# A change to a kernel

A Trainium2 kernel in raw Bass. Each change is traced through the code before it is run; then its result is given, and at the end why.

## The inputs

From the reference program:

~~~python
D_MODEL = 1024
BATCH = 1
SEQ = 512
DEPTH = 1
D_FF = 2816
FOX_HEADS = 8
FOX_HEAD_DIM = 64
FOX_WIDTH = FOX_HEADS * FOX_HEAD_DIM
Q_BLOCK = 128
GLA_HEADS = 4
GLA_DK = 64
GLA_DV = 128
GLA_KEY_WIDTH = GLA_HEADS * GLA_DK
GLA_VAL_WIDTH = GLA_HEADS * GLA_DV
GLA_GATE_RANK = 16
GLA_TAU = 16.0
GLA_CHUNK = 64
NORM_EPS = 1e-6
IN_SPLITS = [FOX_WIDTH, FOX_WIDTH, FOX_WIDTH, FOX_HEADS,
             GLA_KEY_WIDTH, GLA_KEY_WIDTH, GLA_VAL_WIDTH, GLA_GATE_RANK, GLA_VAL_WIDTH,
             D_MODEL, D_MODEL]
D_IN = sum(IN_SPLITS)
IN_OFFSETS = [sum(IN_SPLITS[:i + 1]) for i in range(len(IN_SPLITS) - 1)]
kernel_name = "hybrid_fox_gla_gated_macaron"
_drawn_inputs = setup_inputs
def setup_inputs(seed: int = 0) -> dict:
    key = jax.random.key(seed)
    ks = jax.random.split(key, 24)
    L = DEPTH
    def w(k, shape, fan_in):
        return jax.random.normal(k, shape, jnp.float32) * fan_in ** -0.5
    def gain(k, n):
        return 1.0 + 0.05 * jax.random.normal(k, (L, n), jnp.float32)
    return {
        "x": jax.random.normal(ks[0], (BATCH, SEQ, D_MODEL), jnp.float32),
        "ffn1_pre_g": gain(ks[1], D_MODEL),
        "ffn1_w_gate": w(ks[2], (L, D_MODEL, D_FF), D_MODEL),
        "ffn1_w_up": w(ks[3], (L, D_MODEL, D_FF), D_MODEL),
        "ffn1_w_down": w(ks[4], (L, D_FF, D_MODEL), D_FF),
        "ffn1_post_g": gain(ks[5], D_MODEL),
        "mix_pre_g": gain(ks[6], D_MODEL),
        "w_in": w(ks[7], (L, D_MODEL, D_IN), D_MODEL),
        "b_forget": 0.1 * jax.random.normal(ks[8], (L, FOX_HEADS), jnp.float32),
        "w_alpha_up": w(ks[9], (L, GLA_GATE_RANK, GLA_KEY_WIDTH), GLA_GATE_RANK),
        "b_alpha": 0.1 * jax.random.normal(ks[10], (L, GLA_KEY_WIDTH), jnp.float32),
        "gla_norm_g": gain(ks[11], GLA_VAL_WIDTH),
        "w_branch_fox": w(ks[12], (L, FOX_WIDTH, D_MODEL), FOX_WIDTH),
        "w_branch_gla": w(ks[13], (L, GLA_VAL_WIDTH, D_MODEL), GLA_VAL_WIDTH),
        "w_out": w(ks[14], (L, D_MODEL, D_MODEL), D_MODEL),
        "mix_post_g": gain(ks[15], D_MODEL),
        "ffn2_pre_g": gain(ks[16], D_MODEL),
        "ffn2_w_gate": w(ks[17], (L, D_MODEL, D_FF), D_MODEL),
        "ffn2_w_up": w(ks[18], (L, D_MODEL, D_FF), D_MODEL),
        "ffn2_w_down": w(ks[19], (L, D_FF, D_MODEL), D_FF),
        "ffn2_post_g": gain(ks[20], D_MODEL),
    }
def setup_inputs(seed=0):
    import zlib
    import numpy as np
    out = dict(_drawn_inputs(seed))
    spreads = {}
    factors = {'ffn2_post_g': 3.743}
    for name, (base, spread) in spreads.items():
        noise = np.random.default_rng([zlib.crc32(name.encode()), seed]).standard_normal(out[name].shape)
        drawn = base * np.exp(spread * noise) if base else spread * noise
        out[name] = __import__('jax').numpy.asarray(drawn.astype(out[name].dtype))
    for name, factor in factors.items():
        out[name] = (out[name] * factor).astype(out[name].dtype)
    return out
~~~

## The kernel

This version passes the check below. Parts that the changes do not touch are left out, as marked.

~~~python
from contextlib import ExitStack
import concourse.bass as bass
from concourse import mybir
F32 = mybir.dt.float32
F32R = mybir.dt.float32r
ACT = mybir.ActivationFunctionType
ALU = mybir.AluOpType
AX = mybir.AxisListType
P = 128
N = 512
D = 1024
FF = 2816
KD, KF, TT = D // P, FF // P, N // P
HALF = D // 2
UNIT = 1024
SLOTS = 4
EPS = 1e-6
FOX_H, FOX_D = 8, 64
GLA_H, GLA_DK, GLA_DV, CHUNK = 4, 64, 128, 64
# ... lines 20 to 25 left out
FFN_UNITS = 2 * KF + KF
U_FFN1 = 0
U_MIX = U_FFN1 + FFN_UNITS
(U_SMALL, U_FV, U_GV, U_FILL, U_GATE, U_OUT, U_FFN2) = [
    U_MIX + x for x in (0, 4, 8, 12, 25, 49, 57)]
INPUT = U_FILL - U_MIX
FIRST = (("k", 0), ("q", 0), ("k", 1))
FILLERS = (("q", 1), ("gq", 0), ("gq", 1), ("gk", 0), ("gk", 1), ("k", 2), ("q", 2), ("k", 3), ("q", 3),
# ... lines 34 to 40 stand in the diff
T_GR = (0, 1, 2, 3)
QS, KH, KL = (0, 1), (2, 4), (3, 5)
def slot(u):
    return u % SLOTS
def arrivals(u):
    return 16 * (u // SLOTS + 1)
A_FFN1, A_OUT, A_FFN2 = 0, KF, KF + KD
TILES = 2
PAIRS = 2
def macaron_layer(nc, h_store, x_t, g1cols, x, w1g, w1u, w1d, g1post, gmpre, w_in, b_forget, w_alpha, b_alpha,
                  gla_g, w_bf, w_bg, w_out, gmpost, g2pre, w2g, w2u, w2d, g2post, out):
    with ExitStack() as ctx:
        def sb(name, shape, dt=F32):
            return ctx.enter_context(nc.sbuf_tensor(name, shape, dt))
        def sem(name):
            return ctx.enter_context(nc.semaphore(name))
# ... lines 57 to 64 stand in the diff
        sb("h_rest", [P, D])
        u_hi = sb("u_hi", [P, KD, N], F32R)
        u_lo = sb("u_lo", [P, KD, N], F32R)
# ... lines 68 to 74 stand in the diff
        xt = arena[:, KF - KD:KF, :]
        scr = sb("scr", [P, 7 * 1024])
        silu = scr[:, 0:1024].rearrange("p (b n) -> p b n", b=2)
        scaled = scr[:, 1024:2048]
        junk = scr[:, 2048:3072]
        normed = scr[:, 3072:5120].rearrange("p (b n) -> p b n", b=2)
        rstd_all = scr[:, 3072:3584]
# ... lines 82 to 87 stand in the diff
        ga = scr[:, 3328:4352].rearrange("p (j n) -> p j n", j=2)
        gb = scr[:, 4352:5376].rearrange("p (j n) -> p j n", j=2)
        small = scr[:, 5376:5888]
        gr_tanh = small
        half_sum = scr[0:FOX_D, 5888:6400]
        pair_sum = scr[:, 6400:6912]
        fsum = scr[:, 0:N]
        w_al = scr[:, N:N + 2 * P]
# ... lines 96 to 98 left out
        part = scr[:, 2048:4096].rearrange("p (b n) -> p b n", b=4)
# ... lines 100 to 126 left out
        bank = ctx.enter_context(nc.psum_tensor("bank", [P, 8, HALF], F32))
# ... lines 128 to 137 left out
        hi_ready, lo_ready, unit_used = sem("hi_ready"), sem("lo_ready"), sem("unit_used")
        a_hi_ready, a_lo_ready = sem("a_hi_ready"), sem("a_lo_ready")
        silu_ready, hidden_ready = sem("silu_ready"), sem("hidden_ready")
# ... lines 141 to 143 left out
        normed_ready, uT_ready, uT_hi, uT_lo = sem("normed_ready"), sem("uT_ready"), sem("uT_hi"), sem("uT_lo")
# ... lines 145 to 148 left out
        gq_out, gk_out, h_kept, h_back = sem("gq_out"), sem("gk_out"), sem("h_kept"), sem("h_back")
# ... lines 150 to 166 left out
        og_raw, og_hi_ready = sem("og_raw"), sem("og_hi_ready")
        og_lo_ready, merged = sem("og_lo_ready"), sem("merged")
        gate_sig, gate_mul = sem("gate_sig"), sem("gate_mul")
# ... lines 170 to 175 stand in the diff
        for j in range(2):
            gla_steps += [("attn", 2 * j), ("attn", 2 * j + 1), ("kv", 2 * j), ("kv", 2 * j + 1),
                          ("o", 2 * j), ("ms", 2 * j), ("o", 2 * j + 1), ("ms", 2 * j + 1)]
        cum = scr[:, 2048:2560]
        def heads_of(p, tile):
            return qk[:, p % 2, tile, :]
        def pt_block(part, s):
            hh, qb = steps[s]
            first, step = (qb + 1, TT + 1) if hh % 2 == 0 else ((TT + 1) * (TT - 1 - qb), TT + 2)
            return pt[:, part, first:first + step * qb + 1:step, :]
        def pt_row(part, hh, kb):
            first = (TT + 1) * kb + kb + 1 if hh % 2 == 0 else (TT + 1) * (TT - 1 - kb)
# ... lines 188 to 220 left out
        def gbank(g):
            return bank[:, B_GLA[g % 2 if g >= 2 else 0], :]
        plain = {}
# ... lines 224 to 229 stand in the diff
        @block.sync
        def _(sp):
            def free(u, i=0):
                sp.wait_ge(lo_ready, i + (u - SLOTS + 1))
            def load(u, src, dst=None, i=0):
                free(u, i)
                dst = raw[:, slot(u), :] if dst is None else dst
                sp.dma_start(dst, src).then_inc(raw_in[slot(u)], 16)
            def tiles(u):
                return raw[:, slot(u), :].rearrange("p (k c) -> p k c", k=KD)
# ... lines 240 to 242 left out
            def ffn_loads(u0, wg, wu, wd, peel):
                with sp.Fori(peel // 4, KF // 2) as i:
                    for j in range(4):
                        w = (wg, wu)[j % 2]
                        load(u0 + j, kmajor(w, bass.ds(i * 2 * P + (j // 2) * P, P)), tiles(u0 + j), i * 4)
                with sp.Fori(0, KF // 4) as i:
                    for j in range(4):
                        load(u0 + 2 * KF + j, wd[bass.ds(i * 4 * P + j * P, P), :], None, i * 4)
                for k in range(KF // 4 * 4, KF):
                    load(u0 + 2 * KF + k, wd[k * P:(k + 1) * P, :])
# ... lines 253 to 255 left out
            first = kmajor(w1g, slice(0, P))
# ... lines 257 to 272 left out
            for u in range(U_MIX + 1, U_GATE):
# ... lines 274 to 281 left out
                else:
                    first, col = (U_FV, C_FV) if u < U_GV else (U_GV, C_GV)
# ... lines 284 to 286 left out
            with sp.Fori(0, KD // 4) as i:
                for m in range(4):
# ... lines 289 to 294 left out
                    sp.dma_start(tiles(u + 2)[:, 0:4, :], kmajor(w_bf, bass.ds(col, P))).then_inc(raw_in[slot(u + 2)], 16)
                    sp.dma_start(tiles(u + 2)[:, 4:8, :], kmajor(w_bg, bass.ds(col, P))).then_inc(second_in[m % 2], 16)
            sp.wait_ge(h_kept, 16)
            sp.wait_ge(pv_done, FOX_H)
            sp.dma_start(h[:, :, :], h_store).then_inc(h_back, 16)
            for k in range(KD):
                if k == 2:
                    free(U_OUT + k)
                    for c, arrived in ((0, raw_in[slot(U_OUT + k)]), (HALF, second_in[0])):
                        sp.dma_start(raw[:, slot(U_OUT + k), c:c + HALF],
# ... lines 305 to 311 stand in the diff
            for c in range(2):
                cols = slice(c * HALF, (c + 1) * HALF)
                sp.wait_ge(h_half, c + 1)
                sp.dma_start(out[(TT - 1) * P:N, cols], h[:, TT - 1, cols]).then_inc(out_done, 16)
            sp.wait_ge(out_done, 16 * (TT + 1))
        @block.scalar
        def _(act):
# ... lines 319 to 325 left out
            def split(u, i=0, per=0, second=None):
                act.wait_ge(raw_in[slot(u)], i * (16 * per // SLOTS) + arrivals(u))
                if second is not None:
                    act.wait_ge(*second)
                if not isinstance(i, int) or u + per * i >= SLOTS:
                    act.wait_ge(unit_used, i * per + (u - SLOTS + 1))
                nc.scalar.activation(w_hi[:, slot(u), :], raw[:, slot(u), :], ACT.Copy).then_inc(hi_ready, 1)
            def split_a(u, tile):
                nc.scalar.activation(a_hi[:, slot(u), :], tile, ACT.Copy).then_inc(a_hi_ready, 1)
# ... lines 335 to 385 left out
            def ffn(u0, layer, a0):
# ... lines 387 to 410 left out
                act.wait_ge(hidden_ready, PAIRS + layer * KF + 4)
                pair(KF // 2 - 1, True)
                ud = u0 + 2 * KF
                with act.Fori(0, 4) as i:
                    for j in range(4):
                        split(ud + j + 4, i, 4)
                        act.wait_ge(hidden_ready, i * 4 + (PAIRS + layer * KF + j + 5))
                        split_a(ud + j + 4, arena[:, bass.ds(i * 4 + (j + 4), 1), :])
                for k in (20, 21):
# ... lines 420 to 425 stand in the diff
                    nc.scalar.activation(u_hi[:, k, :], xt[:, k, :], ACT.Copy, scale=g1[:, k:k + 1]).then_inc(u0_hi, 1)
            act.wait_ge(w0_in, 16)
            nc.scalar.activation(w_hi[:, 0, 0:2 * P], raw[:, 0, 0:2 * P], ACT.Copy).then_inc(w0_hi, 1)
# ... lines 429 to 431 left out
            nc.scalar.activation(w_hi[:, 0, 2 * P:UNIT], raw[:, 0, 2 * P:UNIT], ACT.Copy).then_inc(hi_ready, 1)
            split(1)
# ... lines 434 to 500 left out
            for sl in range(SLOTS_B):
# ... lines 502 to 558 left out
                for g in gla_slots.get(sl, ()):
# ... lines 560 to 564 left out
                    if kind == "attn":
# ... lines 566 to 569 left out
                        src = gbank(g).rearrange("p (t c) -> p t c", t=TT)
# ... lines 571 to 592 left out
            def four_tiles(i, last):
                for m in range(4):
                    for j in range(3):
# ... lines 596 to 606 left out
                        mm = k // 3
                        second = (second_in[mm % 2], i * 32 + 16 * (mm // 2 + 1 + (mm + 1) % 2)) if k % 3 == 2 else None
                        split(v + 4, i, 12, second)
            with act.Fori(0, KD // 4 - 1) as i:
                four_tiles(i, False)
            four_tiles(KD // 4 - 1, True)
            act.wait_ge(merged, TILES + KD)
            for k in range(4, KD):
# ... lines 615 to 621 stand in the diff
            V = nc.vector
            def split(u, i=0, per=0):
                dve.wait_ge(hi_ready, i * per + (u + 1))
                V.tensor_tensor(w_lo[:, slot(u), :], raw[:, slot(u), :], w_hi[:, slot(u), :].bitcast(F32),
                                ALU.subtract).then_inc(lo_ready, 1)
            def split_a(a, u, tile, i=0):
                dve.wait_ge(a_hi_ready, i * 4 + (a + 1))
                V.tensor_tensor(a_lo[:, slot(u), :], tile, a_hi[:, slot(u), :].bitcast(F32),
                                ALU.subtract).then_inc(a_lo_ready, 1)
# ... lines 631 to 639 left out
            def uT_rest(q, t):
                dve.wait_ge(uT_hi, q - TT + 1)
                cols = slice(t * P, (t + 1) * P)
                V.tensor_tensor(u_lo[:, :, cols], uT_psum(t), u_hi[:, :, cols].bitcast(F32),
                                ALU.subtract).then_inc(uT_lo, 1)
            def with_gain(r, t):
                dve.wait_ge(post_ms, r + 1)
                if t == 0:
                    dve.wait_ge(g_post_in, 16 * (r // TT + 1))
                if r >= 1:
                    dve.wait_ge(h_new, r)
                V.tensor_tensor(scaled, y_tile(t), g_post.rearrange("p (b n) -> p b n", b=2), ALU.mult).then_inc(y_scaled, 1)
# ... lines 652 to 659 stand in the diff
                r, q = TT * (b - 1), TT * b
                if b == 3:
                    for t in range(TT - 1):
                        with_gain(r + t, t)
                        add(r + t, t)
                    dve.wait_ge(h_new, r + TT - 1)
                    for c in range(2):
                        cols = slice(c * HALF, (c + 1) * HALF)
                        dve.wait_ge(half_ms, c + 1)
                        V.tensor_tensor(scaled[:, cols], bank[:, 6 + c, :], g_post[:, cols], ALU.mult).then_inc(half_scaled, 1)
                    dve.wait_ge(post_rstd, r + TT)
                    dve.wait_ge(half_scaled, 2)
                    for c in range(2):
                        cols = slice(c * HALF, (c + 1) * HALF)
# ... lines 674 to 696 left out
            def ffn(u0, layer, a0):
# ... lines 698 to 735 left out
                dve.wait_ge(hidden_ready, PAIRS + layer * KF + 4)
                pair(KF // 2 - 1, True)
                ud = u0 + 2 * KF
                with dve.Fori(0, 4) as i:
                    for j in range(4):
                        split(ud + j + 4, i, 4)
                        dve.wait_ge(hidden_ready, i * 4 + (PAIRS + layer * KF + j + 5))
                        split_a(a0 + j + 4, ud + j + 4, arena[:, bass.ds(i * 4 + (j + 4), 1), :].rearrange("p o n -> p (o n)"), i)
                for k in (20, 21):
# ... lines 745 to 750 stand in the diff
            V.memset(mean_g[:, :].bitcast(F32), 1.0 / GLA_DV).then_inc(hidden_ready, PAIRS)
            dve.wait_ge(const_step, 8)
            V.tensor_copy(ident_r[:, :], ident[:, :])
            V.tensor_copy(causal[:, :], arena[:, 0, 0:P])
            V.tensor_copy(head_sel[:, :, :].rearrange("p h o -> p (h o)"), arena[:, 1, 0:2 * FOX_H]).then_inc(consts, 1)
            def u_pair(n):
                for k in (2 * n, 2 * n + 1):
                    dve.wait_ge(u0_hi, k + 1)
                    V.scalar_tensor_tensor(u_lo[:, k, :], xt[:, k, :], g1[:, k:k + 1], u_hi[:, k, :].bitcast(F32),
                                           ALU.mult, ALU.subtract).then_inc(u0_lo, 1)
# ... lines 761 to 789 left out
            for s in range(INPUT):
# ... lines 791 to 810 left out
                if s == 4:
# ... lines 812 to 814 left out
                    for j in range(2):
                        for n in range(NCH):
                            cols = slice(n * CHUNK, (n + 1) * CHUNK)
# ... lines 818 to 918 left out
            def four_tiles(i, last):
                for m in range(4):
# ... lines 921 to 931 left out
                    V.tensor_tensor(part[:, s0:s0 + 2, :], sig[:, s0:s0 + 2, :], bank[:, b0 + 2:b0 + 4, :],
                                    ALU.mult).then_inc(gate_mul, 1)
                    dve.wait_ge(gate_mul, i * 4 + (m + 1))
                    V.tensor_tensor(arena[:, bass.ds(i * 4 + m, 1), :], part[:, s0:s0 + 1, :], part[:, s0 + 1:s0 + 2, :],
                                    ALU.add).then_inc(merged, 1)
                    split(v + 6, i, 12)
            with dve.Fori(0, KD // 4 - 1) as i:
                four_tiles(i, False)
            four_tiles(KD // 4 - 1, True)
            dve.wait_ge(merged, TILES + KD)
            for k in range(4, KD):
# ... lines 943 to 949 stand in the diff
            mm = nc.tensor.matmul
            def weights(u, i=0, per=0):
                pe.wait_ge(lo_ready, i * per + (u + 1))
            def feature_product(u, dst, k_tiles=range(KD), rhs_hi=u_hi, rhs_lo=u_lo, k0=0, k1=KD - 1):
                for k in k_tiles:
                    w = slice(k * P, (k + 1) * P)
                    mm(dst, w_hi[:, slot(u), w], rhs_hi[:, k - k0, :], start=k == k0, stop=False)
                    mm(dst, w_hi[:, slot(u), w], rhs_lo[:, k - k0, :], start=False, stop=False)
                    last = mm(dst, w_lo[:, slot(u), w], rhs_hi[:, k - k0, :], start=False, stop=k == k1)
                return last
            def token_product(u, t, first, final):
                s, toks = slot(u), slice(t * P, (t + 1) * P)
                for a, w in ((a_hi, w_hi), (a_hi, w_lo), (a_lo, w_hi)):
                    for c in range(2):
                        last = mm(bank[:, 2 * t + c, :], a[:, s, toks], w[:, s, c * HALF:(c + 1) * HALF],
                                  start=first and a is a_hi and w is w_hi, stop=final and a is a_lo)
                return last
# ... lines 967 to 972 left out
            def last_units(b, u0, a0):
                q = TT * b
                for t in range(TT - 1 if b == 3 else TT):
                    for k in range(4):
                        if t == 0:
                            weights(u0 + k)
                            pe.wait_ge(a_lo_ready, a0 + k + 1)
                        last = token_product(u0 + k, t, False, k == 3)
                        if t == TT - 1:
                            last.then_inc(unit_used, 1)
                        if b < 3 and (t, k) == (2, 1):
                            transposes(q, 0)
                        if b < 3 and (t, k) == (3, 0):
                            transposes(q + 1, 1)
                    if t < TT - 1:
                        last.then_inc(y_done, 1)
            def last_tile(u0):
                toks = slice((TT - 1) * P, TT * P)
                for c in range(2):
                    cols = slice(c * HALF, (c + 1) * HALF)
                    for k in range(4):
                        s = slot(u0 + k)
                        mm(bank[:, 6 + c, :], a_hi[:, s, toks], w_hi[:, s, cols], start=False, stop=False)
                        mm(bank[:, 6 + c, :], a_hi[:, s, toks], w_lo[:, s, cols], start=False, stop=False)
                        last = mm(bank[:, 6 + c, :], a_lo[:, s, toks], w_hi[:, s, cols], start=False, stop=k == 3)
                    last.then_inc(y_half, 1)
            def first_units(b, u0, small_first=False):
                q = TT * b
                def part(j, t0, t1, final=False):
                    toks, s = slice(t0 * P, t1 * P), slot(u0 + j)
                    m = SMALL if small_first and j == 0 else P
                    if t0 == 0:
                        weights(u0 + j)
                    dst = bank[0:m, j, toks]
                    for k in range(KD):
                        w = slice(k * m, (k + 1) * m)
                        mm(dst, w_hi[:, s, w], u_hi[:, k, toks], start=k == 0, stop=False)
                        mm(dst, w_hi[:, s, w], u_lo[:, k, toks], start=False, stop=False)
                        last = mm(dst, w_lo[:, s, w], u_hi[:, k, toks], start=False, stop=k == KD - 1)
                    if final:
                        last.then_inc(unit_used, 1)
                pe.wait_ge(uT_lo, q - TT + 2)
                part(0, 0, 2)
                part(1, 0, 2)
                transposes(q + 2, 2)
                part(2, 0, 2)
                transposes(q + 3, 3)
                part(3, 0, 2)
                pe.wait_ge(uT_lo, q - TT + 4)
                for j in range(4):
                    part(j, 2, 4, True)
            def ffn(u0, layer, a0, b):
                if layer:
                    first_units(b - 1, u0)
                else:
                    earliest_units()
                with pe.Fori(1, KF // 2) as i:
                    for j in range(4):
                        if j % 2 == 0:
                            pe.wait_ge(hidden_ready, i * 2 + (layer * KF + j // 2 + 1))
                        weights(u0 + j, i, 4)
                        feature_product(u0 + j, bank[:, j, :]).then_inc(unit_used, 1)
                ud = u0 + 2 * KF
                def down(k, i=0, first=False):
                    weights(ud + k, i, 4)
                    pe.wait_ge(a_lo_ready, i * 4 + (a0 + k + 1))
                    for n, t in enumerate((0, 2, 3, 1)):
                        if first and t < 2:
                            pe.wait_ge(hidden_ready, PAIRS + layer * KF + KF - 1 + t)
                        last = token_product(ud + k, t, first, False)
                    last.then_inc(unit_used, 1)
                for k in range(4):
                    down(k, first=k == 0)
                with pe.Fori(0, 3) as i:
                    for j in range(4, 8):
                        down(j, i)
# ... lines 1049 to 1054 stand in the diff
                    for j in range(2):
                        dst, w = bank[:, j, :], [slice(k * P, (k + 1) * P) for k in range(KD)]
                        pe.wait_ge(u0_hi, ks[1] + 1)
                        if n == 0 and j == 0:
                            pe.wait_ge(w0_hi, 1)
                        else:
                            pe.wait_ge(hi_ready, j + 1)
# ... lines 1062 to 1090 left out
            for s in range(4, INPUT):
# ... lines 1092 to 1100 left out
                first, banks = (U_FV, FV_BANKS) if v < U_GV else (U_GV, GV_BANKS)
                for kk in range(2):
                    k = 2 * (v - first) + kk
                    w = slice(kk * HALF, (kk + 1) * HALF)
                    for t in range(TT):
                        toks = slice(t * P, (t + 1) * P)
                        dst = bank[:, banks[t], :]
# ... lines 1108 to 1116 left out
            for sl in range(SLOTS_B):
                if sl < NS:
                    hh, qb = steps[sl]
                    kend, toks, p, e = (qb + 1) * P, slice(qb * P, (qb + 1) * P), hh // 2, hh % 2
                    dst = bank[:, B_S[sl % 2], 0:kend]
# ... lines 1122 to 1137 left out
                for g in gla_slots.get(sl, ()):
# ... lines 1139 to 1176 left out
                    if kind == "o":
# ... lines 1178 to 1183 left out
                        for c in range(1, NCH):
                            cols = slice(c * CHUNK, (c + 1) * CHUNK)
# ... lines 1186 to 1217 left out
            with pe.Fori(0, KD // 4) as i:
                for m in range(4):
# ... lines 1220 to 1228 left out
                    feature_product(v + 2, bank[:, b0 + 2, :], range(4), of_hi, of_lo, 0, 3).then_inc(fox_used, 1)
                    pe.wait_ge(og_lo_ready, GLA_H)
                    feature_product(v + 2, bank[:, b0 + 3, :], range(4, 8), og_hi, og_lo, 4, 7).then_inc(unit_used, 1)
            for k in range(4):
                weights(U_OUT + k)
                pe.wait_ge(a_lo_ready, A_OUT + k + 1)
                for t in (2, 3, 0, 1):
                    if k == 0:
                        pe.wait_ge(merged, TILES + (KD - 1 if t >= 2 else KD))
# ... lines 1238 to 1245 stand in the diff
            G.memset(half_neg[:, :], -0.5).then_inc(const_step, 1)
            G.memset(ident[:, :], 0.0).then_inc(const_step, 1)
            G.memset(arena[:, 0, 0:P], 0.0).then_inc(const_step, 1)
            sel = arena[:, 1, 0:2 * FOX_H]
            G.memset(sel, 0.0).then_inc(const_step, 1)
            pool.wait_ge(const_step, 4)
            G.affine_select(out=ident[:, :], in_=ident[:, :], compare_op=ALU.not_equal, fill=1.0, base=0,
# ... lines 1253 to 1282 left out
            for n in range(GLA_H):
                pool.wait_ge(attn_copied, 2 * n + 2)
                for c in range(2):
                    rows = slice(c * CHUNK, (c + 1) * CHUNK)
                    blk = intra[rows, n % 2, :, rows]
                    G.affine_select(out=blk, in_=blk, compare_op=ALU.is_ge, fill=0.0, base=0,
                                    pattern=[[0, TT], [1, CHUNK]], channel_multiplier=-1).then_inc(attn_masked, 1)
            pool.wait_ge(og_lo_ready, GLA_H)
            pool.wait_ge(fox_lo, FOX_H // 2)
            G.dma_start(g_pre, gain(g2pre)).then_inc(g_pre_in, 16)
            G.dma_start(g_post, gain(gmpost)).then_inc(g_post_in, 16)
# ... lines 1294 to 1299 stand in the diff
            G.tensor_scalar(ve_half[:, 0:1], ms_half[:, 0:1], 4 * EPS, None, ALU.add).then_inc(half_ve, 1)
            pool.wait_ge(half_ms, 2)
            pool.wait_ge(half_ve, 1)
            G.tensor_tensor(ve_half[:, 1:2], ve_half[:, 0:1], ms_half[:, 1:2], ALU.add).then_inc(half_ve, 1)
            pool.wait_ge(half_ve, 2)
            n = 3 * TT - 1
            G.tensor_tensor(rstd_post[:, n:n + 1], ve_half[:, 1:2], half_neg[:, :], ALU.pow).then_inc(post_rstd, 1)
# ... lines 1307 to 1309 left out
def kernel(**inputs):
# ... lines 1311 to 1325 left out
    h_store = nc.dram_tensor("h_store", (N, D), F32).ap().rearrange("(t p) d -> p t d", p=P)
# ... lines 1327 to 1329 left out
~~~

## The check

Each version is built for the chip and then run in the instruction-level simulator with its race detector on. The run must end, and the outputs must be finite and agree with the reference within bounds. A version can fail by a data race, a semaphore race, a deadlock, NaN or inf, wrong values, a read of memory that it has not written, or a refusal by the build. The simulator fills memory that was never written with NaN and refuses most reads of bytes that still belong to an earlier tile.

## Change 1, to the kernel above

~~~diff
--- before.py
+++ after.py
@@ -34,7 +34,15 @@
            ("gr", 0), ("gr", 1), ("gr", 2), ("gr", 3))
 FV_BANKS, GV_BANKS = (4, 5, 6, 7), (0, 1, 2, 3)
 B_Z, B_S, B_PT, B_OT, B_FILL, B_GLA = 0, (4, 5), (7, 3), 0, 6, (1, 2)
-U_END = U_FFN2 + FFN_UNITS
+CLASSIC = 2
+QP = KF // 2 - CLASSIC
+STEPS = 7
+U_STR = U_FFN2 + 4 * CLASSIC
+U_DOWN2 = U_STR + STEPS * QP
+U_END = U_DOWN2 + KF
+TOK = N // 2
+BY, BW, BX = ((4, 5), (2, 3)), (6, 7), (0, 1)
+T_3, T_2, T_1, T_4 = range(4)
 MASKED = -1e30
 T_GV, T_GQ, T_GK, T_KST = 12, 16, 18, 20
 T_OG = (T_GK, T_GQ, T_GK + 1, T_GQ + 1)
@@ -57,8 +65,11 @@
         raw = sb("raw", [P, SLOTS, UNIT])
         w_hi = sb("w_hi", [P, SLOTS, UNIT], F32R)
         w_lo = sb("w_lo", [P, SLOTS, UNIT], F32R)
+        with ExitStack() as later:
+            tc = later.enter_context(nc.sbuf_tensor("tc", [P, 4, 2, KD // 2, TOK], F32R))
         a_hi = sb("a_hi", [P, SLOTS, N], F32R)
         a_lo = sb("a_lo", [P, SLOTS, N], F32R)
+        og = sb("og", [P, KD, N], F32R)
         with ExitStack() as later:
             pt = later.enter_context(nc.sbuf_tensor("pt", [P, 2, TT * (TT + 1), P], F32R))
         h = sb("h", [P, TT, D])
@@ -68,7 +79,6 @@
         with ExitStack() as later:
             qk = later.enter_context(nc.sbuf_tensor("qk", [P, 2, 6, N], F32R))
         arena = sb("arena", [P, KF, N])
-        og = sb("og", [P, KD, N], F32R)
         og_hi, og_lo = og[:, 0:GLA_H, :], og[:, GLA_H:KD, :]
         values = og[:, :, :].rearrange("p a n -> p (a n)").rearrange("p (k h b d) -> p k h b d", k=TT, h=FOX_H, b=2)
         of_hi, of_lo = a_hi, a_lo
@@ -82,6 +92,14 @@
         rstd_diag = scr[:, 3584:4096]
         g_pre = scr[:, 5120:6144]
         g_post = scr[:, 6144:7168]
+        both = scr[:, 1024:3072].rearrange("p (m f n) -> p m f n", m=2, f=2)
+        snaps = scr[:, 3072:4608].rearrange("p (s m n) -> p s m n", s=3, m=2)
+        s3_sum = scr[:, 4608:5632].rearrange("p (m k c) -> p m k c", m=2, k=KD // 2)
+        u_sum = arena[:, KF - KD:KF, :]
+        t_sum = arena[:, 6:14, :].rearrange("p a n -> p (a n)").rearrange("p (t k n) -> p t k n", t=4, k=KD // 2)
+        raw_b = h[:, :, :].rearrange("p t d -> p (t d)")
+        pair_raw = [raw[:, :, :].rearrange("p s n -> p (s n)").rearrange("p (m k c) -> p m k c", m=2, k=KD),
+                    raw_b.rearrange("p (m k c) -> p m k c", m=2, k=KD)]
         probs = [scr[:, 0:P], scr[:, P:3 * P], scr[:, 3 * P:6 * P], scr[:, 6 * P:10 * P]]
         intra = scr[:, 1280:2304].rearrange("p (b t c) -> p b t c", b=2, t=TT)
         state = scr[:, 2304:3328].rearrange("p (n v) -> p n v", n=NCH)
@@ -170,6 +188,11 @@
         out_done = sem("out_done")
         y_half, half_ms, half_ve, half_scaled, h_half = (
             sem("y_half"), sem("half_ms"), sem("half_ve"), sem("half_scaled"), sem("h_half"))
+        pair_in = [sem("pair_in0"), sem("pair_in1")]
+        down_in = [sem(f"down_in{i}") for i in range(SLOTS)]
+        u_whole, t_whole, t_hi_ready, t_lo_ready = sem("u_whole"), sem("t_whole"), sem("t_hi_ready"), sem("t_lo_ready")
+        w_sum, snap_done, quad_ready, quad_silu, quad_hidden = (
+            sem("w_sum"), sem("snap_done"), sem("quad_ready"), sem("quad_silu"), sem("quad_hidden"))
         steps = [(hh, qb) for hh in range(FOX_H) for qb in range(TT)]
         NS = len(steps)
         gla_steps = [("kst", 0), ("kst", 1)]
@@ -224,6 +247,24 @@
         for u0, units in ((U_MIX + 1, FIRST), (U_FILL, FILLERS)):
             for m, (kind, n) in enumerate(units):
                 plain[u0 + m] = {"k": C_FK, "q": C_FQ, "gq": C_GQ, "gk": C_GK, "gr": C_GR}[kind] + n * P
+        def w_block(q, f, kh):
+            return pair_raw[q % 2][:, :, kh * KD // 2:(kh + 1) * KD // 2, f * P:(f + 1) * P]
+        def w_source(q, n):
+            return (w_block(q, 0, 0), s3_sum, w_block(q, 0, 0), w_block(q, 0, 1), w_block(q, 1, 0), w_block(q, 1, 1),
+                    w_block(q, 0, 1))[n]
+        def w_slot(w, u):
+            return w[:, slot(u), :].rearrange("p (m k c) -> p m k c", m=2, k=KD // 2)
+        SUMS = {"S3": 1, "S1": 2, "S2": 3, "S4": 4}
+        def summed(q, name):
+            return w_sum, 4 * q + SUMS[name]
+        def str_unit(q, n):
+            return U_STR + STEPS * q + n
+        def y_pair(q):
+            return bank[:, BY[q % 2][0]:BY[q % 2][1] + 1, 0:TOK]
+        w_pair, x_pair = bank[:, BW[0]:BW[1] + 1, 0:TOK], bank[:, BX[0]:BX[1] + 1, 0:TOK]
+        def raw_down2(n):
+            src = raw_b.rearrange("p (s n) -> p s n", s=SLOTS) if n < SLOTS else raw
+            return src[:, slot(U_DOWN2 + n), :]
         def kmajor(w, cols):
             return w[:, cols].rearrange("(k p) c -> p k c", p=P)
         block = ctx.enter_context(nc.Block())
@@ -305,7 +346,29 @@
                                      w_out[k * P:(k + 1) * P, c:c + HALF]).then_inc(arrived, 16)
                 else:
                     load(U_OUT + k, w_out[k * P:(k + 1) * P, :])
-            ffn_loads(U_FFN2, w2g, w2u, w2d, 0)
+            for j in range(4 * CLASSIC):
+                f = j // 2 * P
+                load(U_FFN2 + j, kmajor((w2g, w2u)[j % 2], slice(f, f + P)), tiles(U_FFN2 + j))
+            sp.wait_ge(normed_ready, 2 * TT)
+            sp.dma_start(h_store, h[:, :, :]).then_inc(h_kept, 16)
+            for q in range(QP):
+                if q == 0:
+                    sp.wait_ge(lo_ready, U_STR)
+                elif q == 1:
+                    sp.wait_ge(h_kept, 32)
+                else:
+                    sp.wait_ge(lo_ready, str_unit(q - 2, STEPS))
+                cols = slice((q + CLASSIC) * 2 * P, (q + CLASSIC + 1) * 2 * P)
+                for m, w in enumerate((w2g, w2u)):
+                    sp.dma_start(pair_raw[q % 2][:, m, :, :], kmajor(w, cols)).then_inc(pair_in[q % 2], 16)
+            for n in range(KF):
+                if n < SLOTS:
+                    sp.wait_ge(lo_ready, str_unit(QP - 2, STEPS))
+                else:
+                    sp.wait_ge(lo_ready, U_DOWN2 + n - SLOTS + 1)
+                if n == 2 * SLOTS:
+                    sp.dma_start(h[:, :, :], h_store).then_inc(h_back, 16)
+                sp.dma_start(raw_down2(n), w2d[n * P:(n + 1) * P, :]).then_inc(down_in[slot(U_DOWN2 + n)], 16)
             for t in range(TT - 1):
                 sp.wait_ge(h_new, 8 + t + 1)
                 sp.dma_start(out[t * P:(t + 1) * P, :], h[:, t, :]).then_inc(out_done, 16)
@@ -420,6 +483,81 @@
                     split(ud + k)
                     act.wait_ge(hidden_ready, PAIRS + layer * KF + k + 1)
                     split_a(ud + k, arena[:, k, :])
+            def pair_hi(q, n):
+                u = str_unit(q, n)
+                act.wait_ge(pair_in[q % 2], 32 * (q // 2 + 1))
+                if n in (1, 2, 4, 6):
+                    act.wait_ge(*summed(q, {1: "S3", 2: "S2", 4: "S1", 6: "S4"}[n]))
+                act.wait_ge(unit_used, u - SLOTS + 1)
+                nc.scalar.activation(w_slot(w_hi, u), w_source(q, n), ACT.Copy).then_inc(hi_ready, 1)
+            def down_hi(n):
+                u = U_DOWN2 + n
+                act.wait_ge(down_in[slot(u)], 16 * (n // SLOTS + 1))
+                act.wait_ge(unit_used, u - SLOTS + 1)
+                nc.scalar.activation(w_hi[:, slot(u), :], raw_down2(n), ACT.Copy).then_inc(hi_ready, 1)
+                if n < 2 * CLASSIC:
+                    act.wait_ge(hidden_ready, PAIRS + KF + n + 1)
+                else:
+                    act.wait_ge(quad_hidden, 3 * (n // 2 - CLASSIC) + 3)
+                split_a(u, arena[:, n, :])
+            def snapshot(q, n, src):
+                act.wait_ge(unit_used, str_unit(q, n + 1))
+                if q:
+                    act.wait_ge(quad_ready, 3 * (q - 1) + n + 1)
+                nc.scalar.activation(snaps[:, n, :, :], src, ACT.Copy).then_inc(snap_done, 1)
+            def silu_quads(q, n):
+                if n == 0:
+                    act.wait_ge(quad_ready, 3 * q + 1)
+                    tile, src = both[:, 0, 0, 0:TOK], both[:, 0, 0, 0:TOK]
+                elif n == 1:
+                    act.wait_ge(quad_ready, 3 * q + 3)
+                    tile, src = both[:, 0, 1, :], both[:, 0, 1, :]
+                else:
+                    act.wait_ge(unit_used, str_unit(q, STEPS))
+                    if q:
+                        act.wait_ge(quad_hidden, 3 * q)
+                    tile, src = both[:, 0, 0, TOK:N], bank[:, BY[q % 2][0], 0:TOK]
+                nc.scalar.activation(tile, src, ACT.Silu).then_inc(quad_silu, 1)
+            def t_hi(n, t):
+                act.wait_ge(t_whole, n + 1)
+                nc.scalar.activation(tc[:, t, 0, :, :], t_sum[:, t, :, :], ACT.Copy).then_inc(t_hi_ready, 1)
+            def ffn2():
+                for j in range(4 * CLASSIC):
+                    i, jj = j // 4, j % 4
+                    if jj % 2 == 0:
+                        act.wait_ge(unit_used, U_FFN2 + j + 1)
+                        nc.scalar.activation(silu[:, jj // 2, :], bank[:, jj, :], ACT.Silu).then_inc(silu_ready, 1)
+                    if i < CLASSIC - 1:
+                        split(U_FFN2 + j + 4)
+                    else:
+                        t_hi(jj, (T_3, T_1, T_2, T_4)[jj])
+                        pair_hi(0, jj)
+                for q in range(QP):
+                    for n in range(STEPS):
+                        if q and n == 0:
+                            silu_quads(q - 1, 1)
+                            silu_quads(q - 1, 2)
+                        if n == 1:
+                            snapshot(q, 0, y_pair(q))
+                        if n == 2:
+                            snapshot(q, 1, w_pair)
+                        if n == 3:
+                            snapshot(q, 2, y_pair(q))
+                        if n == 5:
+                            silu_quads(q, 0)
+                        if n == 0:
+                            if q:
+                                pair_hi(q, 3)
+                        elif n <= 3:
+                            pair_hi(q, n + 3)
+                        elif q < QP - 1:
+                            pair_hi(q + 1, n - 4)
+                        else:
+                            down_hi(n - 4)
+                silu_quads(QP - 1, 1)
+                silu_quads(QP - 1, 2)
+                for n in range(3, KF):
+                    down_hi(n)
             def u_pair(n):
                 act.wait_ge(xt_in[n], 16)
                 for k in (2 * n, 2 * n + 1):
@@ -615,7 +753,7 @@
                 split(U_OUT + k)
                 split_a(U_OUT + k, arena[:, k, :])
             boundary(2, U_FFN2)
-            ffn(U_FFN2, 1, A_FFN2)
+            ffn2()
             boundary(3, None)
         @block.vector
         def _(dve):
@@ -652,8 +790,8 @@
             def add(r, t):
                 dve.wait_ge(y_scaled, r + 1)
                 dve.wait_ge(post_rstd, r + 1)
-                if r == TT:
-                    dve.wait_ge(h_back, 16)
+                if r in (TT, 2 * TT):
+                    dve.wait_ge(h_back, 16 * (r // TT))
                 V.scalar_tensor_tensor(h[:, t, :], scaled, rstd_post[:, r:r + 1], h[:, t, :],
                                        ALU.mult, ALU.add).then_inc(h_new, 1)
             def boundary(b, u_next):
@@ -745,6 +883,104 @@
                     split(ud + k)
                     dve.wait_ge(hidden_ready, PAIRS + layer * KF + k + 1)
                     split_a(a0 + k, ud + k, arena[:, k, :])
+            def pair_sum_of(q, name):
+                a11, a12, a21, a22 = w_block(q, 0, 0), w_block(q, 0, 1), w_block(q, 1, 0), w_block(q, 1, 1)
+                out, x, y, op = {"S3": (s3_sum, a11, a21, ALU.subtract), "S1": (a21, a21, a22, ALU.add),
+                                 "S2": (a11, a21, a11, ALU.subtract), "S4": (a12, a12, a11, ALU.subtract)}[name]
+                if name == "S3":
+                    dve.wait_ge(pair_in[q % 2], 32 * (q // 2 + 1))
+                    if q:
+                        dve.wait_ge(lo_ready, str_unit(q - 1, 2))
+                elif name == "S1":
+                    dve.wait_ge(*summed(q, "S3"))
+                elif name == "S2":
+                    dve.wait_ge(*summed(q, "S1"))
+                    dve.wait_ge(lo_ready, str_unit(q, 1))
+                else:
+                    dve.wait_ge(*summed(q, "S2"))
+                    dve.wait_ge(lo_ready, str_unit(q, 4))
+                V.tensor_tensor(out, x, y, op).then_inc(w_sum, 1)
+            def pair_lo(q, n):
+                u = str_unit(q, n)
+                dve.wait_ge(hi_ready, u + 1)
+                V.tensor_tensor(w_slot(w_lo, u), w_source(q, n), w_slot(w_hi, u).bitcast(F32),
+                                ALU.subtract).then_inc(lo_ready, 1)
+            def down_lo(n):
+                u = U_DOWN2 + n
+                dve.wait_ge(hi_ready, u + 1)
+                V.tensor_tensor(w_lo[:, slot(u), :], raw_down2(n), w_hi[:, slot(u), :].bitcast(F32),
+                                ALU.subtract).then_inc(lo_ready, 1)
+                split_a(A_FFN2 + n, u, arena[:, n, :])
+            def quads(q, n):
+                snap, dst, src = ((0, both[:, :, 0, 0:TOK], x_pair), (1, both[:, :, 1, TOK:N], y_pair(q)),
+                                  (2, both[:, :, 1, 0:TOK], w_pair))[n]
+                dve.wait_ge(unit_used, str_unit(q, n + 4))
+                dve.wait_ge(snap_done, 3 * q + snap + 1)
+                if q:
+                    dve.wait_ge(quad_hidden, 3 * (q - 1) + (2, 1, 1)[n])
+                V.tensor_tensor(dst, snaps[:, snap, :, :], src, ALU.add).then_inc(quad_ready, 1)
+            def quad_mul(q, n):
+                f = 2 * (q + CLASSIC)
+                if n == 0:
+                    dve.wait_ge(quad_silu, 3 * q + 2)
+                    V.tensor_tensor(arena[:, f + 1, :], both[:, 0, 1, :], both[:, 1, 1, :], ALU.mult).then_inc(quad_hidden, 1)
+                elif n == 1:
+                    V.tensor_tensor(arena[:, f, 0:TOK], both[:, 0, 0, 0:TOK], both[:, 1, 0, 0:TOK],
+                                    ALU.mult).then_inc(quad_hidden, 1)
+                else:
+                    dve.wait_ge(quad_silu, 3 * q + 3)
+                    V.tensor_tensor(arena[:, f, TOK:N], both[:, 0, 0, TOK:N], bank[:, BY[q % 2][1], 0:TOK],
+                                    ALU.mult).then_inc(quad_hidden, 1)
+            def t_lo(n, t):
+                dve.wait_ge(t_hi_ready, n + 1)
+                V.tensor_tensor(tc[:, t, 1, :, :], t_sum[:, t, :, :], tc[:, t, 0, :, :].bitcast(F32),
+                                ALU.subtract).then_inc(t_lo_ready, 1)
+            def ffn2():
+                for j in range(4 * CLASSIC):
+                    i, jj = j // 4, j % 4
+                    if jj % 2:
+                        dve.wait_ge(unit_used, U_FFN2 + j + 1)
+                        dve.wait_ge(silu_ready, KF + j // 2 + 1)
+                        V.tensor_tensor(arena[:, j // 2, :], silu[:, jj // 2, :], bank[:, jj, :],
+                                        ALU.mult).then_inc(hidden_ready, 1)
+                    if i < CLASSIC - 1:
+                        split(U_FFN2 + j + 4)
+                        continue
+                    t_lo(jj, (T_3, T_1, T_2, T_4)[jj])
+                    if jj == 0:
+                        pair_sum_of(0, "S3")
+                        pair_sum_of(0, "S1")
+                    pair_lo(0, jj)
+                    if jj == 0:
+                        pair_sum_of(0, "S2")
+                    if jj == 3:
+                        pair_sum_of(0, "S4")
+                for q in range(QP):
+                    last = q == QP - 1
+                    for n in range(STEPS):
+                        if n == 0 and q:
+                            pair_lo(q, 3)
+                            pair_sum_of(q, "S4")
+                            quad_mul(q - 1, 0)
+                            quad_mul(q - 1, 1)
+                        if 1 <= n <= 3:
+                            pair_lo(q, n + 3)
+                            if n == 1 and q:
+                                quad_mul(q - 1, 2)
+                            if n > 1 and not last:
+                                pair_sum_of(q + 1, ("S3", "S1")[n - 2])
+                        if n >= 4:
+                            quads(q, n - 4)
+                            if last:
+                                down_lo(n - 4)
+                            else:
+                                pair_lo(q + 1, n - 4)
+                                if n == 4:
+                                    pair_sum_of(q + 1, "S2")
+                for n in range(3):
+                    quad_mul(QP - 1, n)
+                for n in range(3, KF):
+                    down_lo(n)
             V.memset(eps_t[:, :], 4 * EPS).then_inc(merged, TILES)
             V.memset(bias_small[:, :], 0.0).then_inc(bias_set, 1)
             V.memset(c_neg[:, :].bitcast(F32), 0.0)
@@ -943,7 +1179,7 @@
                 split(U_OUT + k)
                 split_a(A_OUT + k, U_OUT + k, arena[:, k, :])
             boundary(2, U_FFN2)
-            ffn(U_FFN2, 1, A_FFN2)
+            ffn2()
             boundary(3, None)
         @block.tensor
         def _(pe):
@@ -1049,6 +1285,65 @@
                 down(16)
                 down(17)
                 last_units(b, ud + 18, a0 + 18)
+            def moving(n, part, k):
+                if n in (0, 3, 6):
+                    kh, th = {0: (0, 0), 3: (1, 0), 6: (1, 1)}[n]
+                    return (u_hi, u_lo)[part][:, kh * KD // 2 + k, th * TOK:(th + 1) * TOK]
+                return tc[:, {1: T_3, 2: T_2, 4: T_1, 5: T_4}[n], part, k, :]
+            def product(q, n, m):
+                u = str_unit(q, n)
+                b = (BY[q % 2], BW, BY[q % 2], BX, BY[q % 2], BW, BY[q % 2])[n][m]
+                dst, first = bank[:, b, 0:TOK], n in (0, 1, 3)
+                for k in range(KD // 2):
+                    w = slice((m * KD // 2 + k) * P, (m * KD // 2 + k + 1) * P)
+                    mm(dst, w_hi[:, slot(u), w], moving(n, 0, k), start=first and k == 0, stop=False, skip_group_check=True)
+                    mm(dst, w_hi[:, slot(u), w], moving(n, 1, k), start=False, stop=False, skip_group_check=True)
+                    last = mm(dst, w_lo[:, slot(u), w], moving(n, 0, k), start=False, stop=k == KD // 2 - 1, skip_group_check=True)
+                return last
+            def ffn2():
+                first_units(2, U_FFN2)
+                for j in range(4, 4 * CLASSIC):
+                    if j % 2 == 0:
+                        pe.wait_ge(hidden_ready, PAIRS + KF + j // 2 - 1)
+                    weights(U_FFN2 + j)
+                    feature_product(U_FFN2 + j, bank[:, j % 4, :]).then_inc(unit_used, 1)
+                for q in range(QP):
+                    for n in range(STEPS):
+                        if n == 0 and q == 1:
+                            pe.wait_ge(hidden_ready, PAIRS + KF + 4)
+                        elif n == 0 and q >= 2:
+                            pe.wait_ge(quad_hidden, 3 * (q - 1))
+                        elif n == 1 and q:
+                            pe.wait_ge(quad_ready, 3 * q)
+                        elif n == 2:
+                            pe.wait_ge(snap_done, 3 * q + 1)
+                        elif n == 3 and q == 0:
+                            pe.wait_ge(hidden_ready, PAIRS + KF + 3)
+                        elif n == 4:
+                            pe.wait_ge(snap_done, 3 * q + 3)
+                        elif n == 6:
+                            pe.wait_ge(quad_ready, 3 * q + 2)
+                        if q == 0 and n in (1, 2, 4, 5):
+                            pe.wait_ge(t_lo_ready, {1: 1, 4: 2, 2: 3, 5: 4}[n])
+                        weights(str_unit(q, n))
+                        product(q, n, 0)
+                        product(q, n, 1).then_inc(unit_used, 1)
+                def down(k, i=0, first=False):
+                    weights(U_DOWN2 + k, i, 4)
+                    pe.wait_ge(a_lo_ready, i * 4 + (A_FFN2 + k + 1))
+                    for t in (0, 1, 3, 2):
+                        if first and t >= 2:
+                            pe.wait_ge(*((quad_hidden, 3 * QP) if t == 2 else (quad_ready, 3 * QP)))
+                        last = token_product(U_DOWN2 + k, t, first, False)
+                    last.then_inc(unit_used, 1)
+                for k in range(4):
+                    down(k, first=k == 0)
+                with pe.Fori(0, 3) as i:
+                    for j in range(4, 8):
+                        down(j, i)
+                down(16)
+                down(17)
+                last_units(3, U_DOWN2 + 18, A_FFN2 + 18)
             def earliest_units():
                 for n in range(KD // 2):
                     ks = (2 * n, 2 * n + 1)
@@ -1238,8 +1533,8 @@
                     last = token_product(U_OUT + k, t, k == 0, False)
                 last.then_inc(unit_used, 1)
             last_units(2, U_OUT + 4, A_OUT + 4)
-            ffn(U_FFN2, 1, A_FFN2, 3)
-            last_tile(U_FFN2 + FFN_UNITS - 4)
+            ffn2()
+            last_tile(U_END - 4)
         @block.gpsimd
         def _(pool):
             G = nc.gpsimd
@@ -1294,6 +1589,20 @@
             between(1, False)
             pool.wait_ge(y_scaled, 2 * TT)
             G.dma_start(g_post, gain(g2post)).then_inc(g_post_in, 16)
+            def quarter(a, kh, th):
+                return a[:, kh * KD // 2:(kh + 1) * KD // 2, th * TOK:(th + 1) * TOK]
+            pool.wait_ge(uT_lo, 2 * TT)
+            for kh, th in ((0, 1), (1, 1), (0, 0), (1, 0)):
+                G.tensor_tensor(quarter(u_sum, kh, th), quarter(u_hi, kh, th).bitcast(F32), quarter(u_lo, kh, th).bitcast(F32),
+                                ALU.add).then_inc(u_whole, 1)
+            b11, b12, b21, b22 = quarter(u_sum, 0, 0), quarter(u_sum, 0, 1), quarter(u_sum, 1, 0), quarter(u_sum, 1, 1)
+            pool.wait_ge(u_whole, 4)
+            G.tensor_tensor(t_sum[:, T_3, :, :], b22, b12, ALU.subtract).then_inc(t_whole, 1)
+            G.tensor_tensor(t_sum[:, T_1, :, :], b12, b11, ALU.subtract).then_inc(t_whole, 1)
+            pool.wait_ge(t_whole, 2)
+            G.tensor_tensor(t_sum[:, T_2, :, :], b22, t_sum[:, T_1, :, :], ALU.subtract).then_inc(t_whole, 1)
+            pool.wait_ge(t_whole, 3)
+            G.tensor_tensor(t_sum[:, T_4, :, :], b21, t_sum[:, T_2, :, :], ALU.subtract).then_inc(t_whole, 1)
             for t in range(TT - 1):
                 post(2 * TT + t, True)
             pool.wait_ge(half_ms, 1)
~~~

### Trace

1. Diff in order.
- Constants: CLASSIC=2, QP=9, STEPS=7, U_STR=131, U_DOWN2=194, U_END=216; BY=((4,5),(2,3)), BW=(6,7), BX=(0,1).
- SBUF: `tc` is laid over a_hi, a_lo and og; og moves up.
- Views: both, snaps, s3_sum in scr; u_sum and t_sum in arena; raw_b over h; pair_raw.
- 15 new semaphores; helpers w_block, w_source, summed, raw_down2.
- SP: 8 classic loads, h spilled to h_store, 9 pair loads, 22 down loads, h reloaded at n==8.
- ACT, DVE, PE: `ffn2` replaces `ffn` for layer 1. DVE `add` waits h_back 32 at r==8.
- Pool: u_sum quarters, then T_3, T_1, T_2, T_4.

2. Space. tc is 4·2·4·256·4 = 32768 bytes; a_hi 8192 + a_lo 8192 + og 16384 = 32768, so tc covers exactly these three and adds nothing. pt (20480) still covers h (16384) plus h_rest (4096). Scr views: both 2048 elements, snaps 1536, s3_sum 1024, disjoint, all ending below 5632. t_sum is 4096 elements, arena rows 6..13; u_sum is rows 14..21.

3. Does tc destroy live data? T_3 lies on a_hi, T_2 on a_lo, T_1 and T_4 on og. `t_hi(0)` follows `act.wait_ge(unit_used, U_FFN2 + j + 1)` with j=4, past every U_OUT and gate product. At the end, `down_hi(0)` writes a_hi after unit_used ≥ 194-3 = 191 = str_unit(8,4), so steps 0..3 of q=8 are done; T_3 is last read at step 1 and T_2 at step 2. Closed.

4. Algebra. S1=a21+a22, S2=S1-a11, S3=a11-a21, S4=a12-S2. T1=b12-b11, T2=b22-T1, T3=b22-b12, T4=b21-T2. BY receives a11·b11, then S2·T2, S1·T1, S4·b22: C12. BW receives S3·T3, then a22·T4. BX holds a12·b21. snap0+X is C11; snap1+Y after step 4 is C22; snap2+W is C21. T4 has the opposite sign to the usual form, and the W term is added, which matches. Destinations agree: f=0/0:TOK, f=1/TOK:N, f=1/0:TOK, with C12 taken straight from BY.

5. In-place sums. S1 overwrites a21 after waiting for S3. S2 overwrites a11 after S1 and `lo_ready, str_unit(q, 1)`, so unit 0 has been split. S4 overwrites a12 after lo_ready str_unit(q,4), past unit 3. ACT's hi waits are S3, S2, S1, S4 for n=1,2,4,6. s3_sum is rewritten only after lo_ready str_unit(q-1,2). All reads are ordered.

6. Accumulation bits. `first` is n in (0,1,3), with start only at k==0. The Trainium skill's PSUM page says a starting matmul clears the bits of its entire bank and quadrants. No other start touches BY between steps 0 and 6, nor BW between 1 and 5; m=0 and m=1 use separate banks. Down starts at k==0 in each of the eight banks.

7. Bank hazards. q=0: BY(4,5) held transposes or old y, past uT_lo 8. BW likewise. BX needs row 2 read: hidden_ready PAIRS+KF+3 at n==3. q=1: BY(2,3) needs row 3: PAIRS+KF+4. Step 2 waits snap_done 3q+1; step 4 waits 3q+3, covering snap1 before BW is rewritten at step 5; step 6 waits quad_ready 3q+2. q=5: step 0 waits quad_hidden 12, the end of q=3; step 1 waits quad_ready 15, the end of q=4.

8. Down over banks 2,3. Can token t=1 collide with `quad_mul(7, 2)`, which reads BY[1]? No PE wait names quad_hidden 24. PE waited quad_ready 26 before step 6 of q=8, signalled by quads(8,1). DVE issues quad_mul(7,2) at q=8, n=1, ahead of it. The skill's VectorE page has a later operation start only after the pipe empties, though it warns that an unheld one can start earlier; its tensor-engine page calls the VectorE queue strict FIFO. The kernel also lets one `consts` increment on the last copy cover ident_r and causal, and down's first write is far later. The ACT read of bank 2 precedes quad_mul(7,2) through quad_silu 24. Banks 0,1 are covered by quad_ready 26; 6,7 by quad_ready 27 before t=3; 4,5 by quad_hidden 27 before t=2. This is the thinnest order, but it holds.

9. Snap and both reuse. snapshot(q,n) waits quad_ready 3(q-1)+n+1, the matching reader. Quads wait quad_hidden 3(q-1)+(2,1,1); the multiply order is f=1, f=0 low, f=0 high, so those counts fit. silu 2 waits quad_hidden 3q. quad_mul 0 waits quad_silu 3q+2, covering both in-place silus.

10. Raw and h. SP spills h after normed_ready 8, once all h_new of boundary 2 are used. Pair 1 enters h after h_kept 32. q=2 waits lo_ready str_unit(0,7)=138. Each pair brings 32 on its parity's semaphore, and waits name full totals. raw_down2(0..3) uses h after q=7's lows; n=4 uses raw after lo_ready 195, past pair 8. n==8 waits lo_ready 199, so all four raw_b slots are read before h is reloaded, and `add` waits h_back 32. The old h_store read had finished: boundary 2 waited h_back 16.

11. Scratch and arena. s3_sum overlaps g_pre and normed. S3(0) waits pair_in, issued behind normed_ready 8; the last transposes complete before unit_used U_FFN2+1, which DVE has met. Pool writes arena 6..21 after uT_lo 8, past the U_OUT splits of rows 6,7. Row 6 is written by q=1 after t_lo_ready 4 was met on PE at q=0, step 5.

12. Deadlock, run by hand. DVE at j=4 waits for pair 0; SP needs lo_ready 131, reached by the split at j=3. pair_hi(0,3) needs unit_used 131, the classic j=7. S2 and S4 of q=0 are issued before ACT needs them. At q=0 n=4 ACT pair_hi(1,0) needs step 3 only. q=1 n=0: silus need step 6, whose weights were ready at n=3. q=2 step 0 needs quad_mul(0,2), issued at q=1 n=1 after pair_lo(1,4), which needs only q=1 step 0. Last q: down_hi(0,1,2) need steps 3,4,5; down_hi(3) needs step 6. Rows 20,21 need quad_hidden 27, reached before down_lo(3). Nothing circles.

13. Counts at the tail. Down covers k 0..17, then last_units at 212..215; last_tile(U_END-4) is 212. down_hi(21) needs unit_used 212, given by down(17). a_hi_ready continues from 30. The silu_ready base KF rests on layer 0 lines not printed.

14. Operands. Engine access patterns have at most three free dimensions; Pool touches only SBUF; PSUM writes are matmuls. Precision: sums are fp32 and split hi/lo again, so the extra error stays of fp32 size.

15. Weighing. No printed line fails. The riskiest new access is down's first write into banks 2,3, closed by quad_ready 26 issued behind quad_mul(7,2) on DVE. Residual risk lies in omitted lines and in the error bound. The forecast is a pass.

Verdict before the run: it passes the check (chance of passing: 82 in 100).

### Result

The version passed the check. It also gave the right result on a Trainium2 chip.

## Why change 1 passed

A near version failed with a semaphore race:

~~~text
SemaphoreRace: SP (I-396) increments semaphore 225:down_in2 from 16 to 32 and is not ordered after Activation (I-1791)'s wait for it >= 16, which can be met by SP (I-388) (incremented it to 16) and also by this update: on hardware the wait may pass after either.
~~~

From that version to this one:

~~~diff
--- before.py
+++ after.py
@@ -365,6 +365,4 @@
                 if n < SLOTS:
                     sp.wait_ge(lo_ready, str_unit(QP - 2, STEPS))
-                elif n < 2 * SLOTS:
-                    sp.wait_ge(lo_ready, str_unit(QP - 1, STEPS))
                 else:
                     sp.wait_ge(lo_ready, U_DOWN2 + n - SLOTS + 1)
~~~

The fragile place is reuse of a `down_in` semaphore. `slot(U_DOWN2)` is 194 % 4 = 2, so loads n=0 and n=4 both increment `down_in[2]`, to 16 and then 32, while `down_hi(0)` waits for `16 * (n // SLOTS + 1)` = 16. A load's increment is safe once it is ordered after the earlier wait, or after the increments that this wait counted.

Here SP waits `U_DOWN2 + n - SLOTS + 1` = 195 on `lo_ready` before load 4. Increment 195 comes from `down_lo(0)`, which waits `hi_ready` 195, and that comes from the activation in `down_hi(0)`, issued behind the `down_in[2]` wait. The chain repeats for n=5, 6 and 7 with 196, 197 and 198.

The near version held those four loads only to `str_unit(QP - 1, STEPS)` = 194. That count proves that pair 8 has left `raw`, so the bytes were safe, but it says nothing of `down_hi(0)`. Its message fits: SP raises `down_in2` from 16 to 32, unordered after Activation's wait for 16. By the arithmetic these are loads 0 and 4 and the wait of `down_hi(0)`.

The deciding rule is the message's: an increment must be ordered after an earlier wait that it could also meet, or after the increments that this wait counted. The Trainium skill's DMA page gives the chip side, since two DMAs in flight on one semaphore can satisfy a wait before the first has fully landed.

The trace in hindsight. The forecast was right. Steps 7 to 12 close most data and bank risks with correct counts. Step 10 comes nearest the decisive place, with "n=4 uses raw after lo_ready 195, past pair 8", but 194 would already give that. What 195 adds, that `down_hi(0)` has passed its `down_in[2]` wait, is never asked, and full totals are discussed only for the pair semaphores. The result settles step 8's doubt about banks 2 and 3 for the checker; the chip run gave right values, which is no proof of that order. It also settles the left-out `silu_ready` base of step 13 and the error bound of step 14.

To carry over. When loads in a new ring share one semaphore per slot, check that each later load waits for something that follows the consumer's wait on the earlier load, or the increments which that wait counts, and not merely for the buffer to be free of its previous contents.
